# A change to a kernel

A Trainium2 kernel in raw Bass. Each change is traced through the code before it is run; then its result is given, and at the end why.

## The inputs

From the reference program:

~~~python
D_MODEL = 2048
BATCH = 1
SEQ = 512
DEPTH = 2
PLE_DIM = 256
N_HEADS = 16
Q_LORA = 512
KV_LORA = 512
QK_NOPE = 128
QK_ROPE = 64
QK_HEAD = QK_NOPE + QK_ROPE
V_HEAD = 128
ATT_WIDTH = N_HEADS * V_HEAD
ROPE_THETA = 10000.0
Q_BLOCK = 128
CONV_WIDTH = D_MODEL
CONV_K = 3
CONV_GROUPS = 16
N_MIXERS = 2
N_MLA = (DEPTH + 1) // 2
N_CONV = DEPTH // 2
EPS = 1e-6
kernel_name = "hybrid_mla_shortconv_ple"
_drawn_inputs = setup_inputs
def setup_inputs(seed: int = 0) -> dict:
    key = jax.random.key(seed)
    ks = jax.random.split(key, 24)
    nrm = lambda k, shape, fan: jax.random.normal(k, shape, jnp.float32) * (fan ** -0.5)
    gain = lambda k, shape: 1.0 + 0.05 * jax.random.normal(k, shape, jnp.float32)
    x = jax.random.normal(ks[0], (BATCH, SEQ, D_MODEL), jnp.float32)
    p = jax.random.normal(ks[1], (DEPTH, BATCH, SEQ, PLE_DIM), jnp.float32)
    offset = jax.random.randint(ks[2], (BATCH, 1), 0, 1024, dtype=jnp.int32)
    positions = offset + jnp.arange(SEQ, dtype=jnp.int32)[None, :]
    norm_g = gain(ks[3], (DEPTH, D_MODEL))
    a_w_in = nrm(ks[4], (N_MLA, D_MODEL, Q_LORA + KV_LORA + QK_ROPE + ATT_WIDTH), D_MODEL)
    a_q_norm_g = gain(ks[5], (N_MLA, Q_LORA))
    a_kv_norm_g = gain(ks[6], (N_MLA, KV_LORA))
    a_w_q_up = nrm(ks[7], (N_MLA, Q_LORA, N_HEADS * QK_HEAD), Q_LORA)
    a_w_kv_up = nrm(ks[8], (N_MLA, KV_LORA, N_HEADS * (QK_NOPE + V_HEAD)), KV_LORA)
    a_qn_g = gain(ks[9], (N_MLA, QK_HEAD))
    a_kn_g = gain(ks[10], (N_MLA, QK_HEAD))
    a_w_out = nrm(ks[11], (N_MLA, ATT_WIDTH, D_MODEL), ATT_WIDTH)
    b_w_in = nrm(ks[12], (N_CONV, D_MODEL, 4 * CONV_WIDTH), D_MODEL)
    b_conv_w = nrm(ks[13], (N_CONV, CONV_K, CONV_WIDTH), CONV_K)
    b_w_out = nrm(ks[14], (N_CONV, CONV_WIDTH, D_MODEL), CONV_WIDTH)
    ple_w_proj = nrm(ks[15], (DEPTH, PLE_DIM, D_MODEL), PLE_DIM)
    ple_norm_g = gain(ks[16], (DEPTH, D_MODEL))
    ple_w_gate = nrm(ks[17], (DEPTH, D_MODEL, D_MODEL), D_MODEL)
    ple_b_gate = 0.02 * jax.random.normal(ks[18], (DEPTH, D_MODEL), jnp.float32)
    return {"x": x, "p": p, "positions": positions, "norm_g": norm_g,
            "a_w_in": a_w_in, "a_q_norm_g": a_q_norm_g, "a_kv_norm_g": a_kv_norm_g,
            "a_w_q_up": a_w_q_up, "a_w_kv_up": a_w_kv_up, "a_qn_g": a_qn_g, "a_kn_g": a_kn_g,
            "a_w_out": a_w_out, "b_w_in": b_w_in, "b_conv_w": b_conv_w, "b_w_out": b_w_out,
            "ple_w_proj": ple_w_proj, "ple_norm_g": ple_norm_g, "ple_w_gate": ple_w_gate,
            "ple_b_gate": ple_b_gate}
def setup_inputs(seed=0):
    import zlib
    import numpy as np
    out = dict(_drawn_inputs(seed))
    spreads = {}
    factors = {'a_q_norm_g': 8.0,
     'a_kv_norm_g': 8.0,
     'a_qn_g': 8.0,
     'a_kn_g': 8.0,
     'ple_b_gate': 64.0,
     'ple_norm_g': 5.997}
    for name, (base, spread) in spreads.items():
        noise = np.random.default_rng([zlib.crc32(name.encode()), seed]).standard_normal(out[name].shape)
        drawn = base * np.exp(spread * noise) if base else spread * noise
        out[name] = __import__('jax').numpy.asarray(drawn.astype(out[name].dtype))
    for name, factor in factors.items():
        out[name] = (out[name] * factor).astype(out[name].dtype)
    return out
~~~

## The kernel

This version passes the check below. Parts that the changes do not touch are left out, as marked.

~~~python
from contextlib import ExitStack
import numpy as np
import concourse.bass as bass
import concourse.mybir as mybir
F32 = mybir.dt.float32
F32R = mybir.dt.float32r
I32 = mybir.dt.int32
ALU = mybir.AluOpType
ACT = mybir.ActivationFunctionType
AX = mybir.AxisListType
P = 128
D = 2048
T = 512
KT = D // P
TT = T // P
# ... lines 16 to 19 left out
LORA = 512
LT = LORA // P
NOPE, ROPE, VH = 128, 64, 128
QKH = NOPE + ROPE
HALF = ROPE // 2
# ... lines 25 to 28 left out
RING = 8
RAW = 4
SLOT = 512
KPS = SLOT // P
SPT = KT // KPS
# ... lines 34 to 38 left out
FIRST_SLOT = {}
_n = 0
for _name, _slots, _ in STAGES:
    FIRST_SLOT[_name] = _n
# ... lines 43 to 45 left out
COLS = {}
_c = 0
for _name, _w in [("norm0", KT), ("norm1", KT), ("kvg", LT), ("qg", LT), ("qn", 1), ("kn", 1), ("pleg0", KT),
                  ("pleg1", KT), ("pleb0", KT), ("pleb1", KT), ("conv", TAPS * KT), ("qrope", ROPE),
                  ("krope", ROPE), ("freq", HALF)]:
# ... lines 51 to 56 stand in the diff
J_ORDER = tuple(j for group in J_GROUPS for j in group)
PACKED = P * TT * (TT + 1) // 2
PT_PARTS = ((0, 512), (512, 1024), (1024, PACKED))
def build(nc, A, out):
    ctx = ExitStack()
    with ctx:
        def sb(name, shape, dt=F32, stack=ctx):
            return stack.enter_context(nc.sbuf_tensor(name, shape, dt))
        def sem(name):
            return ctx.enter_context(nc.semaphore(name))
# ... lines 67 to 77 left out
        w_raw = sb("w_raw", [P, RAW, SLOT])
        w_hi = sb("w_hi", [P, RING, SLOT], F32R)
        w_lo = sb("w_lo", [P, RING, SLOT], F32R)
        U = overlay("region_u", [("U_hi", [P, KT, T], F32R), ("U_lo", [P, KT, T], F32R)],
                    [("e0_raw", [P, KT, T], F32)])
        V = overlay("region_v", [("V_hi", [P, KT, T], F32R), ("V_lo", [P, KT, T], F32R)],
# ... lines 84 to 89 left out
        S = overlay("region_s",
# ... lines 91 to 93 left out
                    [("tile_a", [P, 2, T], F32), ("tile_b", [P, 2, T], F32), ("tile_c", [P, 2, T], F32),
                     ("tile_d", [P, 2, T], F32), ("squares", [P, 2, T], F32), ("total", [P, 2, T], F32),
                     ("p_hi", [P, PLE_KT, T], F32R), ("p_lo", [P, PLE_KT, T], F32R)],
                    [("s_pad", [P, 12, T], F32), ("conv_in", [P, T + TAPS - 1], F32)])
        gates = sb("gates", [P, 2, T])
        rnorm = sb("rnorm", [P, 3, T])
        cols = sb("cols", [P, NCOLS])
        ident = sb("ident", [P, P])
        ident_r = sb("ident_r", [P, P], F32R)
        mask = sb("mask", [P, P])
        mask_r = sb("mask_r", [P, P], F32R)
# ... lines 105 to 107 left out
        pos_i = sb("pos_i", [P, TT], I32)
# ... lines 109 to 123 left out
        U_hi, U_lo, V_hi, V_lo = U["U_hi"], U["U_lo"], V["V_hi"], V["V_lo"]
        tile_a, tile_b, tile_c, tile_d = S["tile_a"], S["tile_b"], S["tile_c"], S["tile_d"]
# ... lines 126 to 129 left out
        banks = ctx.enter_context(nc.psum_tensor("banks", [P, 8, 512], F32))
        scores = banks[:, 4:7, :].rearrange("p b n -> p (b n)")
        STAT_BANK, KR_BANK, KR_TURN_BANK, O_BANK = 4, 6, 7, 7
        TURN_BANK = (0, 1, 2, 0, 3, 1)
        TURN_ROW = (0, 1, 2, 0, 2, 1)
        TURN_GAIN = ("kn", "kn", None, "qn", None, "qn")
        gate_dram = nc.dram_tensor("gate_spill", [KT, P, T], F32, kind="Internal").ap()
        h2_dram = nc.dram_tensor("h2_spill", [KT, P, T], F32, kind="Internal").ap()
        raw_loaded = [sem(f"raw_loaded{i}") for i in range(RAW)]
# ... lines 139 to 145 stand in the diff
        stat_done, root_done, rnorm_done = sem("stat_done"), sem("root_done"), sem("rnorm_done")
        rnorm_sq = sem("rnorm_squared")
        class Stage:
            def __init__(self, name, tiles, before):
                self.name, self.tiles, self.before = name, tiles, before
                self.taken = sem(f"{name}_taken")
                self.slot = FIRST_SLOT[name]
        st_c = Stage("c", 2 * LT, None)
        st_gate = Stage("gate", KT, st_c)
# ... lines 155 to 159 left out
        kr_scaled, kr_turned, kr_ready = sem("kr_scaled"), sem("kr_turned"), sem("kr_ready")
        c_normed, c_hi_done, c_split = sem("c_normed"), sem("c_hi_done"), sem("c_split")
        table_step, angles_ready, sines_ready, tables_ready = (
            sem("table_step"), sem("angles_ready"), sem("sines_ready"), sem("tables_ready"))
        gate_ready, gate_saved = sem("gate_ready"), [sem(f"gate_saved{i}") for i in range(2)]
        proj_done, proj_copied, proj_raw = sem("proj_done"), sem("proj_copied"), sem("proj_raw")
        ss_added, var_k_ready, rstd_k_ready = sem("ss_added"), sem("var_k_ready"), sem("rstd_k_ready")
        var_q_ready, scale_q_ready = sem("var_q_ready"), sem("scale_q_ready")
        k_scaled, rope_terms, q_roped = sem("k_scaled"), sem("rope_terms"), sem("q_roped")
        heads_turned, heads_hi, heads_split = sem("heads_turned"), sem("heads_hi"), sem("heads_split")
        v_hi_done, v_split = sem("v_hi_done"), sem("v_split")
        scores_done, peak_ready, shift_ready = sem("scores_done"), sem("peak_ready"), sem("shift_ready")
        exp_done, inv_ready, probs_ready = sem("exp_done"), sem("inv_ready"), sem("probs_ready")
        probs_turned, pT_hi_done, pT_split = sem("probs_turned"), sem("pT_hi_done"), sem("pT_split")
        pv_done, y_ready, y_hi_done, y_split = sem("pv_done"), sem("y_ready"), sem("y_hi_done"), sem("y_split")
        gate_loaded = [sem(f"gate_loaded{i}") for i in range(2)]
# ... lines 176 to 193 left out
        SQ_X, SQ_C, SQ_E0 = 0, KT, KT + 2 * LT
        SQ_H2, SQ_E1 = SQ_E0 + KT, SQ_E0 + 2 * KT
        STAT_X, STAT_KV, STAT_Q, STAT_E0, STAT_H2, STAT_E1 = range(6)
        STAT_AT = {STAT_X: 0, STAT_KV: 1, STAT_Q: 2, STAT_E0: 1, STAT_H2: 0, STAT_E1: 1}
        STAT_OF = {STAT_X: D, STAT_KV: LORA, STAT_Q: LORA, STAT_E0: D, STAT_H2: D, STAT_E1: D}
        R_SQUARE = 2
        def col(name, n=0, width=1):
            at = COLS[name]
            if isinstance(n, int):
                return cols[:, at + n:at + n + width]
            return cols[:, bass.ds(n + at, width)]
        def f32(ap):
            return ap.bitcast(F32)
# ... lines 207 to 215 left out
        def slot_hi(s0, adv=0):
            if isinstance(adv, int) and s0 + adv >= SLOTS:
                return
            act = nc.scalar
            act.wait_ge(raw_loaded[s0 % RAW], adv * (16 // RAW) + 16 * (s0 // RAW + 1))
            if not isinstance(adv, int) or s0 + adv >= RING:
                act.wait_ge(weights_used, adv + (s0 - RING + 1))
            act.activation(w_hi[:, s0 % RING, :], w_raw[:, s0 % RAW, :], ACT.Copy).then_inc(weights_hi, 1)
        def slot_lo(s0, adv=0):
            if isinstance(adv, int) and s0 + adv >= SLOTS:
                return
            dve = nc.vector
            dve.wait_ge(weights_hi, adv + (s0 + 1))
            dve.tensor_tensor(w_lo[:, s0 % RING, :], w_raw[:, s0 % RAW, :], f32(w_hi[:, s0 % RING, :]),
                              ALU.subtract).then_inc(weights_split, 1)
        def tile_done(eng, st, i, t):
            eng.wait_ge(weights_used, i * 4 * SPT + (st.slot + SPT * (t + 1)))
# ... lines 233 to 238 stand in the diff
            for name, slots, width in STAGES:
# ... lines 240 to 245 stand in the diff
                            w = QW
                        else:
                            w = width
                        sp.dma_start(w_raw[:, k % RAW, 0:w], src[i * RING + k, :, 0:w]).then_inc(
                            raw_loaded[k % RAW], 16)
                turn(0, True)
                if slots > RING:
                    with sp.Fori(1, slots // RING) as i:
                        turn(i, False)
        @block.gpsimd
        def _(pool):
            pool.memset(ident[:], 0.0).then_inc(consts_ready, 1)
            pool.memset(mask[:], 0.0).then_inc(consts_ready, 1)
            pool.memset(ones[:], 1.0).then_inc(consts_ready, 1)
            pool.memset(minus_half[:], -0.5).then_inc(consts_ready, 1)
            pool.memset(eps_col[:], EPS).then_inc(consts_ready, 1)
            pool.wait_ge(consts_ready, 5)
            pool.affine_select(out=ident[:], in_=ident[:], compare_op=ALU.not_equal, fill=1.0, base=0,
                               pattern=[[-1, P]], channel_multiplier=1).then_inc(consts_ready, 1)
            pool.affine_select(out=mask[:], in_=mask[:], compare_op=ALU.is_ge, fill=MASKED, base=0,
                               pattern=[[-1, P]], channel_multiplier=1).then_inc(consts_ready, 1)
# ... lines 267 to 296 left out
        def _(pe):
            def split_mm(dst, parts, start, stop):
                sh, sl, mh, ml = parts
                pe.matmul(dst, sh, mh, start=start, stop=False)
                pe.matmul(dst, sh, ml, start=False, stop=False)
                return pe.matmul(dst, sl, mh, start=False, stop=stop)
            def dense_tile(st, n, adv, t, mov_hi, mov_lo, moving_ready=None):
                if isinstance(n, int) and n < 4:
                    if st.before is not None:
                        pe.wait_ge(st.before.taken, st.before.tiles - 4 + n + 1)
                else:
                    pe.wait_ge(st.taken, n - 3)
                for q in range(SPT):
                    s0 = st.slot + SPT * t + q
                    pe.wait_ge(weights_split, adv + (s0 + 1))
                    for b in range(KPS):
                        k = q * KPS + b
                        if moving_ready is not None:
                            moving_ready(k)
                        w = slice(b * P, (b + 1) * P)
                        mm = split_mm(banks[:, t, :], (w_hi[:, s0 % RING, w], w_lo[:, s0 % RING, w],
                                                       mov_hi[:, k, :], mov_lo[:, k, :]), k == 0, k == KT - 1)
                    mm.then_inc(weights_used, 1)
            def dense(st, mov_hi, mov_lo, ready_sem, hooks=None, ready_hook=None):
                def turn(i, first, last):
                    for t in range(4):
                        ready = (lambda k: pe.wait_ge(ready_sem, k + 1)) if first and t == 0 and ready_sem else None
                        dense_tile(st, i * 4 + t, i * 16, t, mov_hi, mov_lo, ready)
                        if first and hooks and t in hooks:
                            hooks[t]()
                loop(pe, st.tiles // 4, turn)
            def sum_features(stat, sq_to, row, bank):
                pe.wait_ge(summed, sq_to)
# ... lines 330 to 338 stand in the diff
                for b in range(KT // RING):
                    k = q * (KT // RING) + b
                    w = slice(b * ROPE, (b + 1) * ROPE)
                    mm = split_mm(banks[0:ROPE, KR_BANK, :], (w_hi[:, s0 % RING, w], w_lo[:, s0 % RING, w],
                                                              U_hi[:, k, :], U_lo[:, k, :]), k == 0, k == KT - 1)
                mm.then_inc(weights_used, 1)
            def turn_kr():
                pe.wait_ge(kr_scaled, 1)
                for t in range(TT):
                    mm = pe.transpose(banks[:, KR_TURN_BANK, t * ROPE:(t + 1) * ROPE],
                                      tile_a[0:ROPE, 0, t * P:(t + 1) * P], ident[0:ROPE, 0:ROPE])
                mm.then_inc(kr_turned, 1)
# ... lines 351 to 356 left out
            def project(p, t, part):
# ... lines 358 to 362 left out
                for k in range(LT):
                    s0 = FIRST_SLOT["qkv"] + 4 * part + k
                    if t == 0:
                        pe.wait_ge(weights_split, p * RING + (s0 + 1))
                    tok = slice(t * P, (t + 1) * P)
                    mm = split_mm(banks[:, t, 0:width],
# ... lines 369 to 374 left out
            def turn_keys(p, g):
# ... lines 376 to 378 left out
                for t in range(TT):
                    src = keys4[:, t, g, :] if g < 2 else S["k_rope"][:, t, :, :].rearrange("p h f -> p (h f)")
                    mm = pe.transpose(banks[:, TURN_BANK[g], t * P:(t + 1) * P], src, ident[:])
                mm.then_inc(heads_turned, 1)
            def turn_queries(p, g):
# ... lines 384 to 391 left out
                for t in range(TT):
# ... lines 393 to 396 left out
                    mm = pe.transpose(banks[:, TURN_BANK[3 + g], t * P:(t + 1) * P], src, ident[:])
                mm.then_inc(heads_turned, 1)
            def score(p, first, h):
# ... lines 400 to 402 left out
                for j in J_ORDER:
# ... lines 404 to 412 left out
                    mm = split_mm(dst, (qT_hi[r, 2, q], qT_lo[r, 2, q], kT_hi[r, 2, 0:n], kT_lo[r, 2, 0:n]),
# ... lines 414 to 416 left out
            def turn_probs(p, h):
                pe.wait_ge(probs_ready, p * 8 + 4 * (h + 1))
                for group in ((0,), (1, 3), (2,)):
                    for k in group:
                        for j in range(k, TT):
                            at = PT_AT[k] + (j - k) * P
                            mm = pe.transpose(scores[:, at:at + P], probs[:, S_AT[j] + k * P:S_AT[j] + (k + 1) * P],
                                              ident[:])
                    mm.then_inc(probs_turned, 1)
            def weigh_values(p, first, h, parts=((1, 0), (2, 1), (2, 3), (3, 2))):
# ... lines 427 to 430 left out
                for part, k in parts:
                    pe.wait_ge(pT_split, p * 6 + (3 * h + part))
                    src = slice(PT_AT[k], PT_AT[k] + (TT - k) * P)
                    mm = split_mm(banks[:, O_BANK, k * P:], (v_hi[:, k, h * VH:(h + 1) * VH], v_lo[:, k, h * VH:(h + 1) * VH],
                                                             pT_hi[:, src], pT_lo[:, src]), k == 0, k == 2)
                    if k == 2:
                        mm.then_inc(pv_done, 1)
            def attend(p, first, last):
# ... lines 439 to 453 left out
                    turn_keys(p + 1, 1)
                    project(p + 1, 3, 1)
                    turn_keys(p + 1, 2)
                weigh_values(p, first, 1, ((1, 0),))
                if not last:
# ... lines 459 to 464 stand in the diff
                project(0, t, 0)
            for t in range(3):
                project(0, t, 1)
            turn_keys(0, 0)
# ... lines 469 to 476 left out
            def embed(ple, stage, sq0):
                pe.wait_ge(ple.p_split, PLE_KT)
                for n in range(KT):
                    s0 = FIRST_SLOT[stage] + n // 2
                    if n % 2 == 0:
                        pe.wait_ge(weights_split, s0 + 1)
                    if n >= 4:
                        pe.wait_ge(squared, sq0 + n - 3)
                    for k in range(PLE_KT):
                        at = (n % 2) * PLE_KT * P + k * P
                        mm = split_mm(banks[:, 4 + n % 4, :], (w_hi[:, s0 % RING, at:at + P], w_lo[:, s0 % RING, at:at + P],
                                                               S["p_hi"][:, k, :], S["p_lo"][:, k, :]),
                                      k == 0, k == PLE_KT - 1)
                    mm.then_inc(weights_used if n % 2 else ple.e_done, 1)
            pe.wait_ge(y_ready, HEADS)
            embed(ple_a, "e0", SQ_E0)
            dense(st_ple0, V_hi, V_lo, out_a.h_split, {0: lambda: sum_features(STAT_E0, SQ_E0 + KT, 0, STAT_BANK)})
            dense(st_conv, U_hi, U_lo, ple_a.u_split,
                  {0: lambda: sum_features(STAT_H2, SQ_H2 + KT, 1, STAT_BANK)})
            dense(st_bout, V_hi, V_lo, yc_split)
            embed(ple_b, "e1", SQ_E1)
            dense(st_ple1, U_hi, U_lo, out_b.h_split, {0: lambda: sum_features(STAT_E1, SQ_E1 + KT, 0, STAT_BANK)})
        @block.scalar
        def _(act):
            def root(stat, bank):
# ... lines 502 to 532 stand in the diff
            split_slots(slot_hi, FIRST_SLOT["kr"] + RING, 0, RING)
            def hook(t):
# ... lines 535 to 549 stand in the diff
                    act.wait_ge(st_gate.taken, i * 4 + (t + 1))
                    act.activation(gates[:, t % 2, :], gates[:, t % 2, :], ACT.Silu).then_inc(gate_ready, 1)
                    act.wait_ge(gate_ready, i * 4 + (t + 1))
                    act.dma_start(gate_dram[i * 4 + t], gates[:, t % 2, :]).then_inc(gate_saved[t % 2], 16)
                    if first:
                        hook(t)
            loop(act, KT // 4, gate_turn)
            kT_hi, qT_hi = V["kT_hi"], V["qT_hi"]
# ... lines 558 to 560 left out
            def take(p, first, t, part):
# ... lines 562 to 564 left out
                else:
                    act.wait_ge(weights_used, p * RING + (FIRST_SLOT["qkv"] + 4 * (part + 1)))
                if part == 0:
                    if t == 0 and not first:
                        act.wait_ge(v_split, p)
                    act.activation(kv_raw[:, t, :], bank, ACT.Copy).then_inc(proj_copied, 1)
                    act.wait_ge(proj_copied, p * 8 + (t + 1))
                    for h in range(2):
                        mm = act.activation(bank[:, h * NOPE:(h + 1) * NOPE], bank[:, h * NOPE:(h + 1) * NOPE],
                                            ACT.Square, accum_out=ss_k[:, t, h:h + 1])
                else:
                    act.activation(q_raw[:, t, :], bank[:, 0:QW], ACT.Copy).then_inc(proj_copied, 1)
                    act.wait_ge(proj_copied, p * 8 + (TT + t + 1))
                    for h in range(2):
                        mm = act.activation(bank[:, h * QKH:(h + 1) * QKH], bank[:, h * QKH:(h + 1) * QKH],
                                            ACT.Square, accum_out=ss_q[:, t, h:h + 1])
                mm.then_inc(proj_raw, 1)
            def heads_round(p, x):
                dst, row, gain = (kT_hi if x < 3 else qT_hi), TURN_ROW[x], TURN_GAIN[x]
                act.wait_ge(heads_turned, p * 6 + (x + 1))
                act.activation(dst[:, row, :], banks[:, TURN_BANK[x], :], ACT.Copy,
                               scale=col(gain) if gain else 1.0).then_inc(heads_hi, 1)
# ... lines 587 to 589 left out
            def exponent(p, h):
                for n, j in enumerate(J_ORDER):
                    s = slice(S_AT[j], S_AT[j] + (j + 1) * P)
                    act.wait_ge(shift_ready, p * 8 + (4 * h + n + 1))
                    act.activation(probs[:, s], scores[:, s], ACT.Exp, bias=shift[:, j:j + 1],
                                   scale=scale_q[:, j, h:h + 1], accum_out=row_sum[:, j:j + 1]).then_inc(exp_done, 1)
# ... lines 596 to 636 left out
                    v_round(p + 1)
                y_round(p, 1)
            for side in range(2):
                act.wait_ge(gate_saved[side], 16 * KT // 2)
            for side in range(2):
# ... lines 642 to 648 stand in the diff
            heads_round(0, 0)
            heads_round(0, 1)
# ... lines 651 to 656 stand in the diff
                act.dma_start(tile_a[:, half, :], src[n]).then_inc(o.res_loaded[half], 16)
            def output(st, o, ple, layer, src, dst_hi):
                load_res(o, src, 0, 0)
                load_res(o, src, 1, 1)
                act.dma_start(gates[:], A["p"][layer].rearrange("k p n -> p k n")).then_inc(ple.p_loaded, 16)
                def turn(i, first, last):
                    for t in range(4):
                        if last and t == 0:
                            act.wait_ge(ple.p_loaded, 16)
                        if last and t < PLE_KT:
                            act.activation(S["p_hi"][:, t, :], gates[:, t, :], ACT.Copy).then_inc(ple.p_hi, 1)
                        split_slots(slot_hi, st.slot + RING + SPT * t, i * 16, SPT)
                        act.wait_ge(st.taken, i * 4 + (t + 1))
                        act.activation(dst_hi[:, i * 4 + t, :], tile_b[:, t % 2, :], ACT.Copy).then_inc(o.h_hi, 1)
# ... lines 671 to 673 left out
            def embed(ple, stage, e_raw, sq0):
                for n in range(KT):
                    if n % 2:
                        act.wait_ge(weights_used, FIRST_SLOT[stage] + n // 2 + 1)
# ... lines 678 to 681 left out
                    act.activation(squares[:, n % 2, :], banks[:, 4 + n % 4, :], ACT.Square).then_inc(squared, 1)
                    if n % 2:
                        slot_hi(FIRST_SLOT[stage] + RING + n // 2)
            def gated(st, ple, stat, layer, dst_dram, sq0):
                root_at = stat
                def turn(i, first, last):
                    for t in range(4):
# ... lines 689 to 698 left out
                        if layer == 0:
                            act.activation(U_hi[:, i * 4 + t, :], tile_d[:, t % 2, :], ACT.Copy,
                                           scale=col("norm1", i * 4 + t)).then_inc(ple.u_hi, 1)
# ... lines 702 to 708 left out
            def conv_turn(i, first, last):
                for t in range(4):
# ... lines 711 to 713 left out
                    if t == 2:
                        act.wait_ge(st_conv.taken, i * 4 + 3)
                        act.activation(tile_b[:, 0, :], tile_b[:, 0, :], ACT.Silu).then_inc(silu_done, 1)
                act.wait_ge(conv_ready, i + 1)
                act.activation(V_hi[:, i, :], tile_c[:, 0, :], ACT.Copy).then_inc(yc_hi, 1)
# ... lines 719 to 727 left out
        def _(dve):
            def add_square(at, row, first, parity):
                dve.wait_ge(squared, at + 1)
                if first:
                    dve.tensor_copy(total[:, row, :], squares[:, parity, :]).then_inc(summed, 1)
                else:
                    dve.wait_ge(summed, at)
                    dve.tensor_tensor(total[:, row, :], total[:, row, :], squares[:, parity, :], ALU.add).then_inc(
                        summed, 1)
            def invert(stat):
                r = rnorm[:, STAT_AT[stat], :]
                dve.wait_ge(root_done, stat + 1)
                dve.reciprocal(r, r).then_inc(rnorm_done, 1)
                dve.wait_ge(rnorm_done, stat + 1)
# ... lines 742 to 770 stand in the diff
                dve.scalar_tensor_tensor(tile_b[:, n % 2, :], c_raw[:, n, :], col("kvg" if n < LT else "qg", n % LT),
                                         R(STAT_KV if n < LT else STAT_Q), ALU.mult, ALU.mult).then_inc(c_normed, 1)
                dve.wait_ge(c_hi_done, n + 1)
                dve.tensor_tensor(V["c_lo"][:, n, :], tile_b[:, n % 2, :], f32(V["c_hi"][:, n, :]),
                                  ALU.subtract).then_inc(c_split, 1)
# ... lines 776 to 780 left out
            def angles():
                two_pi = 2 * np.pi
                parts, rest = [], two_pi
                for bits in (5, 13, 21):
                    part = float(np.floor(rest * 2.0 ** bits) / 2.0 ** bits)
                    parts.append(part)
                    rest -= part
# ... lines 788 to 793 stand in the diff
                    ins = dve.tensor_scalar(ang[:, t * HALF:(t + 1) * HALF], col("freq", 0, HALF), pos_f[:, t:t + 1], None,
                                            ALU.mult)
                step(ins)
                for s in range(2):
                    turns, r = tile_c[:, 1, n:2 * n], tile_c[:, s, 0:n]
                    step(dve.tensor_scalar(turns, ang, 1 / two_pi, 0.25 * s, ALU.mult, ALU.add))
                    step(dve.tensor_scalar(turns, turns, magic, None, ALU.add))
                    step(dve.tensor_scalar(turns, turns, -magic, None, ALU.add))
                    src = ang
                    for part in parts:
                        step(dve.scalar_tensor_tensor(r, turns, -part, src, ALU.mult, ALU.add))
                        src = r
                    step(dve.tensor_scalar(r, r, 0.5 * np.pi * s, 3.1415925, ALU.add, ALU.min))
                    dve.tensor_scalar(r, r, -3.1415925, None, ALU.max).then_inc(angles_ready, 1)
            def rotary_tables():
                dve.wait_ge(sines_ready, 2)
# ... lines 810 to 820 left out
            kr_tok = tile_a[:, 1, 0:TT * ROPE].rearrange("p (t f) -> p t f", t=TT)
            kr_tmp = tile_a[:, 1, TT * ROPE:].rearrange("p (t f) -> p t f", t=TT)
            def take_kr():
                dve.wait_ge(kr_turned, 1)
                step(dve.tensor_copy(kr_tok, banks[:, KR_TURN_BANK, 0:TT * ROPE].rearrange("p (t f) -> p t f", t=TT)))
                step(dve.tensor_tensor(kr_tmp, kr_tok, kr_tok, ALU.mult))
                step(dve.tensor_reduce(ss_kr[:], kr_tmp, AX.X, ALU.add))
            def rotate_kr():
                step(dve.tensor_tensor(kr_tmp[:, :, 0:HALF], kr_tok[:, :, HALF:], tables[:, 1, 1, :, 0:HALF], ALU.mult))
# ... lines 830 to 847 stand in the diff
            def gate_turn(i, first, last):
                for t in range(4):
                    split_slots(slot_lo, st_gate.slot + RING + SPT * t, i * 16, SPT)
                    tile_done(dve, st_gate, i, t)
                    if not (first and t < 2):
                        dve.wait_ge(gate_saved[t % 2], i * 32 + 16 * (t // 2))
                    dve.tensor_tensor(gates[:, t % 2, :], banks[:, t, :], R(STAT_X), ALU.mult).then_inc(st_gate.taken, 1)
# ... lines 855 to 861 left out
            def k_variance(p):
# ... lines 863 to 866 left out
                dve.tensor_scalar(var_k[:], ss_sum[:], 1.0 / QKH, EPS, ALU.mult, ALU.add).then_inc(var_k_ready, 1)
            def scale_keys(p):
# ... lines 869 to 871 left out
                dve.tensor_tensor(k_rope[:], kr_rot[:].unsqueeze(2).to_broadcast([P, TT, 2, ROPE]),
                                  r.to_broadcast([P, TT, 2, ROPE]), ALU.mult).then_inc(k_scaled, 1)
# ... lines 874 to 923 left out
            def gate_head(p, h):
                dve.wait_ge(pv_done, p * 2 + (h + 1))
                dve.wait_ge(gate_loaded[h], p * 16 + 16)
                dve.tensor_tensor(gates[:, h, :], banks[:, O_BANK, :], gates[:, h, :], ALU.mult).then_inc(y_ready, 1)
            def attend(p, first, last):
# ... lines 929 to 951 left out
                if not last:
                    for x in range(2, 6):
                        heads_rest(p + 1, x)
                    split_slots(slot_lo, nxt + 5, p * RING, 3)
                gate_head(p, 1)
# ... lines 957 to 963 stand in the diff
            rotate_queries(0, 1)
            heads_rest(0, 2)
# ... lines 966 to 971 stand in the diff
                    for t in range(4):
                        n = i * 4 + t
                        if last and t < PLE_KT:
                            dve.wait_ge(ple.p_hi, t + 1)
                            dve.tensor_tensor(S["p_lo"][:, t, :], gates[:, t, :], f32(S["p_hi"][:, t, :]),
                                              ALU.subtract).then_inc(ple.p_split, 1)
                        split_slots(slot_lo, st.slot + RING + SPT * t, i * 16, SPT)
                        tile_done(dve, st, i, t)
                        dve.wait_ge(o.res_loaded[t % 2], i * 32 + 16 * (t // 2 + 1))
                        dve.tensor_tensor(tile_b[:, t % 2, :], banks[:, t, :], tile_a[:, t % 2, :], ALU.add).then_inc(
                            st.taken, 1)
                        dve.wait_ge(o.h_hi, n + 1)
                        dve.tensor_tensor(dst_lo[:, n, :], tile_b[:, t % 2, :], f32(dst_hi[:, n, :]),
                                          ALU.subtract).then_inc(o.h_split, 1)
# ... lines 986 to 991 left out
            def gated(st, ple, stat, layer, h_hi, h_lo, e_raw, sq0):
                def turn(i, first, last):
                    for t in range(4):
# ... lines 995 to 999 left out
                        dve.scalar_tensor_tensor(tile_b[:, half, :], e_raw[:, n, :], col(f"pleg{layer}", n), R(stat),
                                                 ALU.mult, ALU.mult).then_inc(ple.e_normed, 1)
# ... lines 1002 to 1027 left out
            def conv_turn(i, first, last):
                r, r2 = R(STAT_H2), rnorm[:, R_SQUARE, :]
                for t in range(4):
# ... lines 1031 to 1040 left out
                    elif t == 1:
# ... lines 1042 to 1048 left out
                        dve.scalar_tensor_tensor(taps[2], conv_in[:, 1:T + 1], col("conv", i * TAPS + 1), taps[1],
                                                 ALU.mult, ALU.add).then_inc(tap_done, 1)
                        dve.wait_ge(tap_done, i * 3 + 2)
                        dve.scalar_tensor_tensor(taps[1], conv_in[:, 0:T], col("conv", i * TAPS), taps[2],
                                                 ALU.mult, ALU.add).then_inc(tap_done, 1)
                    elif t == 2:
                        dve.tensor_tensor(tile_b[:, 0, :], ps, r, ALU.mult).then_inc(st_conv.taken, 1)
                    else:
                        dve.tensor_tensor(tile_b[:, 1, :], ps, r, ALU.mult).then_inc(st_conv.taken, 1)
                        dve.wait_ge(silu_done, i + 1)
                        dve.wait_ge(tap_done, i * 3 + 3)
                        dve.tensor_tensor(taps[2], tile_b[:, 0, :], taps[1], ALU.mult).then_inc(conv_part, 1)
                        dve.wait_ge(conv_part, i + 1)
                        dve.wait_ge(st_conv.taken, i * 4 + 4)
                        dve.tensor_tensor(tile_c[:, 0, :], tile_b[:, 1, :], taps[2], ALU.mult).then_inc(conv_ready, 1)
                dve.wait_ge(yc_hi, i + 1)
                dve.tensor_tensor(V_lo[:, i, :], tile_c[:, 0, :], f32(V_hi[:, i, :]), ALU.subtract).then_inc(yc_split, 1)
# ... lines 1066 to 1068 left out
            gated(st_ple1, ple_b, STAT_E1, 1, U_hi, U_lo, V["e1_raw"], None)
def _tiles(w):
    k, n = w.shape
    return np.ascontiguousarray(
        w.reshape(k // SLOT, KPS, P, n // P, P).transpose(3, 0, 2, 1, 4).reshape(-1, P, SLOT))
def _columns(v, width=P):
    return v.reshape(-1, width).T
def _layout(a):
# ... lines 1077 to 1083 stand in the diff
    kv = a["a_w_kv_up"][0].reshape(LT, P, PAIRS, 2, 2, P).transpose(2, 0, 1, 4, 3, 5).reshape(PAIRS, LT, P, 512)
    q = a["a_w_q_up"][0].reshape(LT, P, PAIRS, QW).transpose(2, 0, 1, 3)
    q = np.concatenate([q, q[..., :SLOT - QW]], axis=3)
    arrays["w_qkv"] = np.concatenate([kv, q], axis=1).reshape(PAIRS * RING, P, SLOT)
    arrays["w_aout"] = _tiles(a["a_w_out"][0])
    arrays["w_ple0"], arrays["w_ple1"] = (_tiles(a["ple_w_gate"][i]) for i in range(2))
    for i in range(2):
        e = a["ple_w_proj"][i].reshape(PLE_KT, P, RING, 2, P).transpose(2, 1, 3, 0, 4)
# ... lines 1092 to 1109 left out
def kernel(**inputs):
    import concourse.bacc as bacc
    from concourse.bass_utils import run_bass_kernel_spmd
    arrays = _layout({k: np.asarray(v) for k, v in inputs.items()})
    nc = bacc.Bacc("TRN2", target_bir_lowering=False, num_devices=1, dynamic_dma_scratch_size=1024)
    A = {k: nc.dram_tensor("in_" + k, v.shape, mybir.dt.from_np(v.dtype), kind="ExternalInput").ap() for k, v in arrays.items()}
# ... lines 1116 to 1119 left out
~~~

## The check

Each version is built for the chip and then run in the instruction-level simulator with its race detector on. The run must end, and the outputs must be finite and agree with the reference within bounds. A version can fail by a data race, a semaphore race, a deadlock, NaN or inf, wrong values, a read of memory that it has not written, or a refusal by the build. The simulator fills memory that was never written with NaN and refuses most reads of bytes that still belong to an earlier tile.

## Change 1, to the kernel above

~~~diff
--- before.py
+++ after.py
@@ -51,6 +51,8 @@
     COLS[_name] = _c
     _c += _w
 NCOLS = _c
+X_CHUNKS = ((0, 2), (2, 4), (4, 8), (8, 12), (12, KT))
+assert RING == 2 * SPT
 S_AT = {3: 0, 2: 512, 0: 896, 1: 1024}
 PT_AT = {0: 0, 1: 512, 3: 896, 2: 1024}
 J_GROUPS = ((3,), (2, 0), (1,))
@@ -139,7 +141,8 @@
         weights_hi = sem("weights_hi")
         weights_split = sem("weights_split")
         weights_used = sem("weights_used")
-        cols_loaded, x_loaded = sem("cols_loaded"), [sem(f"x_loaded{i}") for i in range(KT // 4)]
+        cols_loaded, x_loaded = sem("cols_loaded"), [sem(f"x_loaded{i}") for i in range(len(X_CHUNKS))]
+        pos_loaded = sem("pos_loaded")
         consts_ready, consts_r = sem("consts_ready"), sem("consts_rounded")
         u_hi, u_split = sem("u0_hi"), sem("u0_split")
         squared, summed = sem("squared"), sem("squares_summed")
@@ -233,6 +236,9 @@
         def split_slots(step, s0, adv, n):
             for k in range(n):
                 step(s0 + k, adv)
+        def load_x(eng, c):
+            a, b = X_CHUNKS[c]
+            eng.dma_start(V["x_raw"][:, a:b, :], A["x"][a:b].rearrange("k p n -> p k n")).then_inc(x_loaded[c], 16)
         block = ctx.enter_context(nc.Block())
         @block.sync
         def _(sp):
@@ -240,6 +246,9 @@
                 src, s0 = A["w_" + name], FIRST_SLOT[name]
                 def turn(i, first):
                     for k in range(RING):
+                        if first and s0 + k == RAW:
+                            for c in range(3, len(X_CHUNKS)):
+                                load_x(sp, c)
                         if not (first and s0 + k < RAW):
                             sp.wait_ge(weights_split, i * RING + (s0 + k - RAW + 1))
                         if name == "qkv" and k >= RING // 2:
@@ -330,9 +339,24 @@
                 if stat:
                     pe.wait_ge(root_done, stat if bank == STAT_BANK else stat - 1)
                 pe.matmul(banks[:, bank, :], ones[:], total[:, row, :], start=True, stop=True).then_inc(stat_done, 1)
+            for q in range(SPT):
+                for b in range(KPS):
+                    k = q * KPS + b
+                    pe.wait_ge(u_split, k + 1)
+                    for t in range(2):
+                        s0 = 2 * q + t
+                        if b == 0:
+                            pe.wait_ge(weights_split, s0 + 1)
+                        w = slice(b * P, (b + 1) * P)
+                        mm = split_mm(banks[:, t, :], (w_hi[:, s0, w], w_lo[:, s0, w], U_hi[:, k, :], U_lo[:, k, :]),
+                                      k == 0, k == KT - 1)
+                        if b == KPS - 1:
+                            mm.then_inc(weights_used, 1)
             pe.wait_ge(consts_ready, 7)
-            pe.wait_ge(consts_r, 2)
-            dense(st_c, U_hi, U_lo, u_split, {1: lambda: sum_features(STAT_X, SQ_X + KT, 0, STAT_BANK)})
+            for n in range(2, 2 * LT):
+                dense_tile(st_c, n, n // 4 * 16, n % 4, U_hi, U_lo)
+                if n == 2:
+                    sum_features(STAT_X, SQ_X + KT, 0, STAT_BANK)
             for q in range(RING):
                 s0 = FIRST_SLOT["kr"] + q
                 pe.wait_ge(weights_split, s0 + 1)
@@ -459,6 +483,7 @@
                     for g in range(3):
                         turn_queries(p + 1, g)
                 weigh_values(p, first, 1, ((2, 1), (2, 3), (3, 2)))
+            pe.wait_ge(consts_r, 2)
             pe.wait_ge(c_split, 2 * LT)
             for t in range(TT):
                 pe.wait_ge(st_gate.taken, KT - TT + t + 1)
@@ -502,31 +527,41 @@
                 act.wait_ge(stat_done, stat + 1)
                 act.activation(rnorm[:, STAT_AT[stat], :], banks[:, bank, :], ACT.Sqrt,
                                bias=eps_col[:, 0:1], scale=1.0 / STAT_OF[stat]).then_inc(root_done, 1)
+            load_x(act, 0)
             act.dma_start(cols[:], A["cols"]).then_inc(cols_loaded, 16)
+            load_x(act, 1)
+            load_x(act, 2)
+            act.dma_start(pos_i[:], A["pos"]).then_inc(pos_loaded, 16)
             x_raw = V["x_raw"]
-            for c in range(KT // 4):
-                act.dma_start(x_raw[:, 4 * c:4 * c + 4, :], A["x"][4 * c:4 * c + 4].rearrange("k p n -> p k n")).then_inc(
-                    x_loaded[c], 16)
-            act.dma_start(pos_i[:], A["pos"]).then_inc(cols_loaded, 16)
-            act.wait_ge(consts_ready, 7)
-            act.activation(ident_r[:], ident[:], ACT.Copy).then_inc(consts_r, 1)
-            act.activation(mask_r[:], mask[:], ACT.Copy).then_inc(consts_r, 1)
-            act.wait_ge(cols_loaded, 32)
-            for c in range(KT // 4):
-                slot_hi(c)
-                act.wait_ge(x_loaded[c], 16)
-                for k in range(4 * c, 4 * c + 4):
-                    act.activation(U_hi[:, k, :], x_raw[:, k, :], ACT.Copy, scale=col("norm0", k)).then_inc(u_hi, 1)
-            split_slots(slot_hi, 4, 0, 4)
+            for k in range(KT):
+                if k % KPS == 0:
+                    split_slots(slot_hi, k // 2, 0, 2)
+                for c, (a, b) in enumerate(X_CHUNKS):
+                    if k == a:
+                        act.wait_ge(x_loaded[c], 16)
+                if k == 0:
+                    act.wait_ge(cols_loaded, 16)
+                act.activation(U_hi[:, k, :], x_raw[:, k, :], ACT.Copy, scale=col("norm0", k)).then_inc(u_hi, 1)
             for k in range(KT):
                 if k >= 2:
                     act.wait_ge(summed, k - 1)
                 act.activation(squares[:, k % 2, :], x_raw[:, k, :], ACT.Square).then_inc(squared, 1)
+                if k % KPS == KPS - 1:
+                    split_slots(slot_hi, RING + k // 2 - 1, 0, 2)
+            act.wait_ge(consts_ready, 7)
+            act.activation(ident_r[:], ident[:], ACT.Copy).then_inc(consts_r, 1)
+            act.activation(mask_r[:], mask[:], ACT.Copy).then_inc(consts_r, 1)
             c_raw = V["c_raw"]
             for n in range(2 * LT):
-                split_slots(slot_hi, st_c.slot + RING + SPT * n, 0, SPT)
+                if n > 0:
+                    split_slots(slot_hi, st_c.slot + RING + SPT * n, 0, SPT)
                 if n == 0:
                     root(STAT_X, STAT_BANK)
+                if n == LT:
+                    for s in range(2):
+                        act.wait_ge(angles_ready, s + 1)
+                        act.activation(tile_d[:, s, 0:TT * HALF], tile_c[:, s, 0:TT * HALF], ACT.Sin).then_inc(
+                            sines_ready, 1)
                 act.wait_ge(st_c.taken, n + 1)
                 act.wait_ge(summed, SQ_C + n - 1)
                 act.activation(squares[:, n % 2, :], c_raw[:, n, :], ACT.Square).then_inc(squared, 1)
@@ -535,15 +570,10 @@
                 if t == 0:
                     root(STAT_KV, STAT_BANK)
                     root(STAT_Q, STAT_BANK + 1)
-                if t in (1, 2):
-                    for n in (range(3) if t == 1 else range(3, 2 * LT)):
+                else:
+                    for n in range(3 * t - 3, min(3 * t, 2 * LT)):
                         act.wait_ge(c_normed, n + 1)
                         act.activation(V["c_hi"][:, n, :], tile_b[:, n % 2, :], ACT.Copy).then_inc(c_hi_done, 1)
-                if t == 2:
-                    for s in range(2):
-                        act.wait_ge(angles_ready, s + 1)
-                        act.activation(tile_d[:, s, 0:TT * HALF], tile_c[:, s, 0:TT * HALF], ACT.Sin).then_inc(
-                            sines_ready, 1)
             def gate_turn(i, first, last):
                 for t in range(4):
                     split_slots(slot_hi, st_gate.slot + RING + SPT * t, i * 16, SPT)
@@ -642,7 +672,6 @@
                 load_gate(side, side)
             for t in range(TT):
                 take(0, True, t, 0)
-            split_slots(slot_hi, FIRST_SLOT["qkv"] + RING, 0, 4)
             act.wait_ge(kr_ready, 1)
             for t in range(3):
                 take(0, True, t, 1)
@@ -651,6 +680,7 @@
             take(0, True, 3, 1)
             for x in range(2, 6):
                 heads_round(0, x)
+            split_slots(slot_hi, FIRST_SLOT["qkv"] + RING, 0, 4)
             v_round(0)
             loop(act, PAIRS, attend)
             def load_res(o, src, n, half):
@@ -742,29 +772,22 @@
             def R(stat):
                 return rnorm[:, STAT_AT[stat], :]
             x_raw = V["x_raw"]
-            dve.wait_ge(cols_loaded, 32)
-            for c in range(KT // 4):
-                slot_lo(c)
-                dve.wait_ge(x_loaded[c], 16)
-                for k in range(4 * c, 4 * c + 4):
-                    dve.wait_ge(u_hi, k + 1)
-                    dve.scalar_tensor_tensor(U_lo[:, k, :], x_raw[:, k, :], col("norm0", k), f32(U_hi[:, k, :]),
-                                             ALU.mult, ALU.subtract).then_inc(u_split, 1)
-            split_slots(slot_lo, 4, 0, 4)
+            for k in range(KT):
+                if k % KPS == 0:
+                    split_slots(slot_lo, k // 2, 0, 2)
+                for c, (a, b) in enumerate(X_CHUNKS):
+                    if k == a:
+                        dve.wait_ge(x_loaded[c], 16)
+                if k == 0:
+                    dve.wait_ge(cols_loaded, 16)
+                dve.wait_ge(u_hi, k + 1)
+                dve.scalar_tensor_tensor(U_lo[:, k, :], x_raw[:, k, :], col("norm0", k), f32(U_hi[:, k, :]),
+                                         ALU.mult, ALU.subtract).then_inc(u_split, 1)
             for k in range(KT):
                 add_square(SQ_X + k, 0, k == 0, k % 2)
+                if k % KPS == KPS - 1:
+                    split_slots(slot_lo, RING + k // 2 - 1, 0, 2)
             c_raw = V["c_raw"]
-            for n in range(2 * LT):
-                split_slots(slot_lo, st_c.slot + RING + SPT * n, 0, SPT)
-                if n == 0:
-                    invert(STAT_X)
-                tile_done(dve, st_c, 0, n)
-                dve.tensor_tensor(c_raw[:, n, :], banks[:, n % 4, :], R(STAT_X), ALU.mult).then_inc(st_c.taken, 1)
-                add_square(SQ_C + n, n // LT, n % LT == 0, n % 2)
-            split_slots(slot_lo, FIRST_SLOT["kr"] + RING, 0, RING)
-            dve.wait_ge(weights_used, FIRST_SLOT["kr"] + RING)
-            dve.tensor_tensor(tile_a[0:ROPE, 0, :], banks[0:ROPE, KR_BANK, :], rnorm[0:ROPE, STAT_AT[STAT_X], :],
-                              ALU.mult).then_inc(kr_scaled, 1)
             def norm_c(n):
                 if n >= 2:
                     dve.wait_ge(c_split, n - 1)
@@ -788,6 +811,7 @@
                 parts.append(float(rest))
                 magic = 1.5 * 2 ** 23
                 n = TT * HALF
+                dve.wait_ge(pos_loaded, 16)
                 step(dve.tensor_copy(pos_f[:], pos_i[:]))
                 ang = tile_c[:, 0, n:2 * n]
                 for t in range(TT):
@@ -830,18 +854,32 @@
                 step(dve.tensor_tensor(kr_tmp[:, :, HALF:], kr_tok[:, :, 0:HALF], tables[:, 1, 1, :, HALF:], ALU.mult))
                 step(dve.tensor_tensor(kr_tok, kr_tok, tables[:, 1, 0, :, :], ALU.mult))
                 dve.tensor_tensor(kr_rot[:], kr_tok, kr_tmp, ALU.add).then_inc(kr_ready, 1)
+            for n in range(2 * LT):
+                if n > 0:
+                    split_slots(slot_lo, st_c.slot + RING + SPT * n, 0, SPT)
+                if n == 0:
+                    invert(STAT_X)
+                if n < 2:
+                    dve.wait_ge(weights_used, RING)
+                else:
+                    tile_done(dve, st_c, 0, n)
+                dve.tensor_tensor(c_raw[:, n, :], banks[:, n % 4, :], R(STAT_X), ALU.mult).then_inc(st_c.taken, 1)
+                add_square(SQ_C + n, n // LT, n % LT == 0, n % 2)
+                if n == LT - 1:
+                    angles()
+            split_slots(slot_lo, FIRST_SLOT["kr"] + RING, 0, RING)
+            dve.wait_ge(weights_used, FIRST_SLOT["kr"] + RING)
+            dve.tensor_tensor(tile_a[0:ROPE, 0, :], banks[0:ROPE, KR_BANK, :], rnorm[0:ROPE, STAT_AT[STAT_X], :],
+                              ALU.mult).then_inc(kr_scaled, 1)
             def hook(t):
                 if t == 0:
                     take_kr()
                     invert(STAT_KV)
-                if t == 1:
-                    invert(STAT_Q)
-                    for n in range(3):
+                else:
+                    if t == 1:
+                        invert(STAT_Q)
+                    for n in range(3 * t - 3, min(3 * t, 2 * LT)):
                         norm_c(n)
-                if t == 2:
-                    for n in range(3, 2 * LT):
-                        norm_c(n)
-                    angles()
                 if t == 3:
                     rotary_tables()
                     rotate_kr()
@@ -957,7 +995,6 @@
             dve.wait_ge(kr_ready, 1)
             k_variance(0)
             scale_keys(0)
-            split_slots(slot_lo, FIRST_SLOT["qkv"] + RING, 0, 4)
             rotate_queries(0, 0)
             heads_rest(0, 0)
             heads_rest(0, 1)
@@ -966,6 +1003,7 @@
             query_variance(0)
             for x in range(3, 6):
                 heads_rest(0, x)
+            split_slots(slot_lo, FIRST_SLOT["qkv"] + RING, 0, 4)
             loop(dve, PAIRS, attend)
             def output(st, o, ple, dst_hi, dst_lo):
                 def turn(i, first, last):
@@ -1077,7 +1115,9 @@
     w_in = a["a_w_in"][0]
     c_q, c_kv, k_r, gate = np.split(w_in, [LORA, 2 * LORA, 2 * LORA + ROPE], axis=1)
     arrays = {}
-    arrays["w_c"] = _tiles(np.concatenate([c_kv, c_q], axis=1))
+    w_c = _tiles(np.concatenate([c_kv, c_q], axis=1))
+    pair = w_c[:RING].reshape(2, SPT, P, SLOT).transpose(1, 0, 2, 3)
+    arrays["w_c"] = np.concatenate([pair.reshape(RING, P, SLOT), w_c[RING:]])
     per = KT // RING
     arrays["w_kr"] = k_r.reshape(RING, per, P, ROPE).transpose(0, 2, 1, 3).reshape(RING, P, per * ROPE)
     arrays["w_gate"] = _tiles(gate)
~~~

### Trace

1. Hunks in order.
 - Constants: `X_CHUNKS`, five chunks covering 0..16; assert RING == 2*SPT (8 == 2*4).
 - Semaphores: five `x_loaded`, new `pos_loaded`.
 - `load_x` helper; SP issues chunks 3 and 4 just before slot 4.
 - PE: tiles 0 and 1 of stage c interleaved over slots 0..7 (banks 0, 1), then `dense_tile` for n = 2..7; the `consts_r` wait moves to before `c_split`.
 - ACT: loads reordered; x rounding mixed with slots 0..7; squares mixed with slots from RING up; c loop skips its split at n == 0; Sin moves to n == LT; c_hi rounding spread over hooks 1..3.
 - ACT and DVE: the split of qkv+8..11 moves later.
 - DVE: the same reordering; the c loop moves below the helper definitions; `angles()` runs at n == LT-1 and waits `pos_loaded`.
 - Host: the first eight `w_c` slots permuted.

2. Does the host order match the PE's `s0 = 2 * q + t`? `w_c[:RING].reshape(2, SPT, ...)` is indexed (t, q); `transpose(1, 0, 2, 3)` gives (q, t), flattened to 2q+t. Both ends agree. Slots 8 and up are unchanged.

3. PE interleave. For q = 0, b = 0: `u_split` >= 1, `weights_split` >= 1 for slot 0 and >= 2 for slot 1. At b = 3, t = 0 increments `weights_used` to 1 and t = 1 to 2. Last trip: slots 6 and 7 bring it to 8. So `weights_used` >= s+1 still means slot s is used. The two accumulation groups are in banks 0 and 1, so the `start=True` of one does not clear the other's bits, since the Trainium skill limits that clearing to one bank. DVE waits `weights_used` >= RING for n < 2, which covers both banks.

4. Early weights. ACT at k = 0, 4, 8, 12 rounds slots 0-1, 2-3, 4-5, 6-7; DVE does the lows at the same k. SP slot 4 waits `weights_split` >= 1, given by DVE at k = 0, so slot 4 arrives before ACT needs it at k = 8. Chunks 3 and 4 are issued before that wait. No cycle here.

5. x loads and gains. `x_loaded[c]` is waited at k = 0, 2, 4, 8, 12 on both ACT and DVE, and `cols_loaded` >= 16 at k = 0. One DMA per semaphore, so 16 means fully landed. The `pos_i` read in `angles()` has `pos_loaded` >= 16 in front of it. Closed.

6. Squares loop. At `k % KPS == KPS - 1` the call is `split_slots(slot_hi, RING + k // 2 - 1, 0, 2)`.
 - k = 3: 8 + 1 - 1 = 8, slots 8, 9.
 - k = 7: 8 + 3 - 1 = 10, slots 10, 11.
 - k = 11: 8 + 5 - 1 = 12, slots 12, 13.
 - k = 15: 8 + 7 - 1 = 14, slots 14, 15.
 This prepares eight slots, 8..15. `slot_hi(15)` waits `weights_used` >= 8, which PE reaches without further input. DVE matches with the same expression. After this loop `weights_hi` and `weights_split` both reach 16.

7. Does the c loop resume at slot 16? Its line is `split_slots(slot_hi, st_c.slot + RING + SPT * n, 0, SPT)` under `if n > 0`. n = 0 would have been 8..11 and is skipped. n = 1 is 0 + 8 + 4 = 12, slots 12..15. Those four were already done in step 6. n = 2 is 16..19; n = 7 is 36..39; the next call starts at `FIRST_SLOT["kr"] + RING` = 40. So 12..15 are split twice, on ACT and on DVE, both guarded by `n > 0`.

8. Is the repeat merely redundant? `slot_hi(12)` at n = 1 waits `raw_loaded[0]` >= 16*(12//4+1) = 64 and `weights_used` >= 12 - 8 + 1 = 5. Both were met at the first split. It then reads `w_raw[:, 0, :]` and writes `w_hi[:, 4, :]`.
 - `w_raw` slot 0: SP issues slot 16 into the same place after `weights_split` >= 16 - 4 + 1 = 13. The first `slot_lo(12)` supplies that at k = 11, and slot 16's DMA then follows. The repeated `slot_hi(12)` waits for 64 on that semaphore, not 80, so nothing orders its read after the DMA's write. Nor does SP wait for the repeat. The two accesses are unordered.
 - `w_hi` slot 4: PE tile 3 reads it as slot 12 after `weights_split` >= 13, met long before.

9. Could another wait order ACT's rewrite against PE tile 3? Before n = 1, ACT has passed `root(STAT_X)`, which needs `stat_done` from the matmul issued after tile 2, and `st_c.taken` >= 1, which DVE gives after `weights_used` >= 8. These place ACT after tile 2, `weights_used` = 12. Tile 3 needs `weights_used` 13..16, which no ACT wait demands before the repeat. Tile 3 itself has n = 3 < 4 and `st.before` is None, so PE enters it right after the statistics matmul. ACT writing `w_hi[:, 4..7, :]` and PE reading it therefore overlap with no order.

10. DVE repeat: `slot_lo(12)` waits `weights_hi` >= 13, already 16 or more, so it does not even wait for ACT's repeated write of `w_hi[:, 4, :]`, which it reads. It writes `w_lo[:, 4, :]` beside PE tile 3. DVE is at n = 1 after its n = 0 take, which again implies nothing about slots 12..15. A third unordered pair.

11. Later effects. `weights_hi` and `weights_split` now run four ahead of the true slot number. SP's wait for slot 20 is `weights_split` >= 17, reached by the first repeated low, so slot 20 can be issued into `w_raw` slot 0 without slot 16 having been split. Values would go wrong too, and a `raw_loaded` semaphore would carry two DMAs in flight. Could it hang instead? Extra increments only let waits on those two counters pass early, and `weights_used` keeps its count on PE, so a hang is not the first result.

12. Remaining places.
 - `angles()` after n = 3: ACT at n = 3 supplies the square that DVE's `add_square` needs, and ACT's Sin at n = 4 waits `angles_ready`, which DVE gives before its n = 4 work. ACT rounds slots 24..27 before Sin. No cycle.
 - Hooks: norm_c n = 0..2, 3..5, 6..7 on both engines, the same ranges. `rotary_tables` still waits `sines_ready` >= 2.
 - `eps_col` is read by `root`, after ACT's `consts_ready` >= 7. PE keeps its own `consts_ready` wait, and `consts_r` >= 2 precedes attention.
 - The moved qkv+8..11 split appears on both engines in the same place in the slot sequence; the attention lines that use it are partly left out, and nothing printed contradicts it.

13. Weighing. The double split of slots 12..15 lies on every schedule, with unordered accesses between ACT and PE on `w_hi`, DVE and PE on `w_lo`, and the slot 16 DMA and ACT on `w_raw`. It occurs early in stage c, ahead of any output comparison. The semaphore effect and the wrong values come behind it. The forecast is that the race detector stops the run with a data race.

Verdict before the run: it fails with a data race (chance of passing: 3 in 100).

### Result

The version failed with a data race.

~~~text
RaceCondition: Single-core race (core 0)
READ(w_raw) without proper synchronization with prior op WRITE(w_raw) that updates raw_loaded0 to 80, but this READ only waited on raw_loaded0 >= 64. The prior op is SDMA packets on HWDGE queue of SP (qSPDynamicHW) engines 0,1,2,3,4,5,6,7,8,9,10,11,12,13,14,15 (#18 on engine 0).
Prior Instruction I-80 :  SP DMACopy out=[dt.float32@w_raw_set:[[2048, 128], [1, 512]], R64[SP_bcreg0_lo:SP_bcreg0_hi]] in=[dt.float32@in_w_c_set:R[SP_tmp_78][[512, 128], [1, 512]], R64[SP_bcreg0_lo:SP_bcreg0_hi]] queue=qSPDynamicHW mode=Copy oob_is_err=True cce_op=AluOpType.bypass single_packet=False ant_dge_precooked=True  update:S[raw_loaded0]+=16
Current Instruction I-6897 : ACT Activation wait:S[weights_used]>=5 out=[dt.float32r@w_hi_set+2048:[[4096, 128], [1, 512]]] in=[dt.float32@w_raw_set:[[2048, 128], [1, 512]], 0, 1, 0] func=ActivationFunctionType.Copy  update:S[weights_hi]++1
~~~

## Trying a fix

Steps 7 and 8 found this fault: the ACT Activation I-6897, waiting `raw_loaded0` >= 64 and `weights_used` >= 5, is the repeated `slot_hi(12)`, and SP's I-80 is slot 16's DMA, reaching 80. Both `n > 0` guards must resume at slot 16.

~~~diff
--- before.py
+++ after.py
@@ -554,5 +554,5 @@
             c_raw = V["c_raw"]
             for n in range(2 * LT):
-                if n > 0:
+                if n > 1:
                     split_slots(slot_hi, st_c.slot + RING + SPT * n, 0, SPT)
                 if n == 0:
@@ -856,5 +856,5 @@
                 dve.tensor_tensor(kr_rot[:], kr_tok, kr_tmp, ALU.add).then_inc(kr_ready, 1)
             for n in range(2 * LT):
-                if n > 0:
+                if n > 1:
                     split_slots(slot_lo, st_c.slot + RING + SPT * n, 0, SPT)
                 if n == 0:
~~~

The squares loop prepares slots 8..15 and n = 2 resumes at 16, so every slot is split once and both counters match slot numbers again. Slots 16..19 need `weights_used` up to 12, which tile 2 supplies, so no cycle appears. The remaining risk is a fault hidden behind the first: the earlier `angles()` and Sin on `tile_c` and `tile_d`, or the moved qkv split against attention lines left out. Neither shows a conflict in print. Chance of passing: 88 in 100.

The patched version passed the check.

The pass confirms that slots 12..15 were the only fault the check found, and that the earlier `angles()`, the moved Sin and the later qkv split hold in the simulator; the patched version was not run on a chip. The patch cures the fault and adds no wait. It gives up no part of the change, and no other printed loop needs the same mend. Neither hunk was tested alone.

## Why change 1 failed

The rule that decides the case is in the code: one split per slot keeps the refill and use counts valid. In the passing kernel the same split line ran from n = 0, but only slots 0..7 had been split before it. By the code a chip would be harmed: the repeat raises `weights_split` to 20 with slots 16..19 unsplit, so tile 4 can multiply stale weights (not run).

The trace in hindsight. Steps 6 to 8 decided it, and they hold.

Recounted: the thresholds on `weights_split` are 13 for slot 16 and 17 for slot 20, and the message's output offset 2048 is ring slot 4 times 512, the place that step 8 names.

The overlaps on `w_hi` and `w_lo` in steps 9 and 10 and the counter drift in step 11 come from the same repeat; the patched version has none of them. Its pass also settles, for the simulator, the left-out attention lines on which step 12 leaned.

To carry over. When part of a ring-buffer prefetch is moved to an earlier loop, list the slot numbers both loops handle and check that each engine that takes part in the split handles each slot exactly once, because the refill and use waits count splits and do not name slots.
